# A change to a kernel

A Trainium2 kernel in raw Bass. Each change is traced through the code before it is run; then its result is given, and at the end why.

## The inputs

From the reference program:

~~~python
D_MODEL = 1024
BATCH = 1
SEQ = 512
DEPTH = 1
GLA_HEADS = 4
GLA_DK = 128
GLA_DV = 128
GLA_RANK = 16
GLA_TAU = 16.0
GLA_CHUNK = 64
CONV_CH = D_MODEL // 2
CONV_K = 3
SWA_Q_HEADS = 8
SWA_KV_HEADS = 2
SWA_HEAD_DIM = 64
SWA_WINDOW = 128
D_FF = 2816
FFN_CONV_K = 3
N_BRANCH = 3
EPS = 1e-6
MIX_SIZES = (
    GLA_HEADS * GLA_DK,
    GLA_HEADS * GLA_DK,
    GLA_HEADS * GLA_DV,
    GLA_HEADS * GLA_DV,
    GLA_RANK,
    CONV_CH,
    CONV_CH,
    CONV_CH,
    SWA_Q_HEADS * SWA_HEAD_DIM,
    SWA_KV_HEADS * SWA_HEAD_DIM,
    SWA_KV_HEADS * SWA_HEAD_DIM,
    N_BRANCH * D_MODEL,
)
D_IN_TOTAL = sum(MIX_SIZES)
N_META = 16
D_MIX = 2 * D_MODEL
HG_WIDTH = D_MIX // 2
HG_DK = 128
HG_HEADS = HG_WIDTH // 128
HG_DV = HG_WIDTH // HG_HEADS
HG_KEY = HG_HEADS * HG_DK
HG_CHUNK = 16
M2_WIDTH = D_MIX - HG_WIDTH
M2_HEADDIM = 64
M2_HEADS = M2_WIDTH // M2_HEADDIM
M2_STATE = 128
M2_GROUPS = 2
M2_HPG = M2_HEADS // M2_GROUPS
M2_GN = M2_GROUPS * M2_STATE
M2_CONV = 4
def setup_inputs(seed=0):
    out = dict(first_inputs(seed))
    for name, value in second_inputs(seed + 1).items():
        if name != "x":
            out[name + "_2"] = value
    return out
def setup_inputs(seed=0):
    import zlib
    import numpy as np
    out = dict(_drawn_inputs(seed))
    spreads = {}
    factors = {'gla_b_alpha': 8.0,
     'gla_norm_g': 7.108,
     'swa_sinks': 8.0,
     'g_ffn': 3.373,
     'hg_lb_logits_2': 8.0,
     'hg_norm_w_2': 3.248,
     'm2_conv_b_2': 3.42,
     'm2_d_2': 2.761,
     'ffn_conv_b_2': 4.798}
    for name, (base, spread) in spreads.items():
        noise = np.random.default_rng([zlib.crc32(name.encode()), seed]).standard_normal(out[name].shape)
        drawn = base * np.exp(spread * noise) if base else spread * noise
        out[name] = jnp.asarray(drawn.astype(out[name].dtype))
    for name, factor in factors.items():
        out[name] = (out[name] * factor).astype(out[name].dtype)
    return out
~~~

## The kernel

This version passes the check below. Parts that the changes do not touch are left out, as marked.

~~~python
from contextlib import ExitStack
import numpy as np
import concourse.bass as bass
from concourse import mybir
ALU = mybir.AluOpType
ACT = mybir.ActivationFunctionType
AXX = mybir.AxisListType.X
F32 = mybir.dt.float32
F32R = mybir.dt.float32r
I32 = mybir.dt.int32
P = 128
D = 1024
KD = D // P
SEQ = 512
META = 16
T2 = META + SEQ
BLK = 128
NBLK = SEQ // BLK
BANK = 512
EPS = 1e-6
GLA_H, GLA_C, GLA_RANK, GLA_TAU = 4, 64, 16, 16.0
SWA_G, SWA_T, SWA_HD, SWA_W = 2, 4, 64, 128
# ... lines 23 to 26 left out
M2_T, M2_H, M2_G, M2_P = 8, 16, 2, 64
# ... lines 28 to 30 left out
PER = 8
RAW = 3
SPL = 3
AHEAD = SPL - 1
def plan():
    groups = []
    def full(kind, n, matrix, col, op="u", k=KD, k0=0):
        groups.append((kind, n, [(matrix, k0 + i, col, op, i) for i in range(k)]))
# ... lines 39 to 47 left out
    full("sk", 0, "w_in", o["sk"])
    full("sv", 0, "w_in", o["sv"])
    for t in range(SWA_T):
        full("sq", t, "w_in", (o["sq"] + t * SWA_HD, o["sq"] + (t + SWA_T) * SWA_HD))
    for t in range(CONV_T):
        for name in ("cc", "cx", "cb"):
            full(name, t, "w_in", o[name] + t * P)
    for m in range(KD):
        for br, matrix in enumerate(("w_gla_o", "w_conv_o", "w_swa_o")):
            full("gate", (m, br), "w_in", o["gates"] + br * D + m * P)
            full("y", (m, br), matrix, m * P, "y%d" % br, 4)
    for m in range(KD):
        full("wo", m, "w_o", m * P, "m")
    for j in range(FT):
        full("up", (j, 0), "w_up", j * P)
        full("up", (j, 1), "w_up", FF + j * P)
    for m in range(KD):
        full("down", m, "w_down", m * P, "a", FT)
    first2 = len(groups)
    hq, hf, hi, hg, mz, mx, mb, mc, dt = 0, 1024, 2048, 3072, 4096, 5120, 6144, 6400, 6656
    for h in range(HG_H):
        full("hf", h, "w_in_2", hf + h * P)
        full("hq", h, "w_in_2", hq + h * P)
        full("hi", h, "w_in_2", hi + h * P)
        full("hg", h, "w_in_2", hg + h * P)
    full("dt", 0, "w_in_2", dt)
    for g in range(M2_G):
        full("mb", g, "w_in_2", mb + g * P)
    for g in range(M2_G):
        full("mc", g, "w_in_2", mc + g * P)
# ... lines 78 to 85 stand in the diff
        full("up2", (j, 0), "ffn_w_up_2", j * P)
        full("up2", (j, 1), "ffn_w_up_2", FF + j * P)
    for m in range(KD):
        full("down2", m, "ffn_w_down_2", m * P, "a", FT)
    return groups, first2
GROUPS, FIRST2 = plan()
NG = len(GROUPS)
FIRST_UNIT = [0]
for _g in GROUPS:
    FIRST_UNIT.append(FIRST_UNIT[-1] + len(_g[2]))
UNITS = [u for g in GROUPS for u in g[2]]
SLABS = -(-len(UNITS) // PER)
GROUP_OF = {(k, i): n for n, (k, i, _) in enumerate(GROUPS)}
ENDS = sorted({FIRST_UNIT[g + 1] - 1 for g in range(NG)}
              | {min(PER * (s + 1), len(UNITS)) - 1 for s in range(SLABS)})
END_NO = {u: n + 1 for n, u in enumerate(ENDS)}
def group_end(g):
    return END_NO[FIRST_UNIT[g + 1] - 1]
def slab_end(s):
    return END_NO[min(PER * (s + 1), len(UNITS)) - 1]
# ... lines 106 to 108 left out
TURN = []
_used = [0] * (SLOTS1 + SLOTS2)
for _n in range(NG):
    TURN.append(_used[slot_of(_n)])
    _used[slot_of(_n)] += 1
LAST1 = [max(n for n in range(FIRST2) if slot_of(n) == s) for s in range(SLOTS1)]
def columns(g):
    kind = GROUPS[g][0]
    if g < FIRST2 or kind == "down2":
        return META, T2
    return (USED, T2) if kind in ("oh", "om", "up2") else (0, T2)
def base_of(g):
    n = columns(g)[1] - columns(g)[0]
    if g < FIRST2:
        return slot_of(g) * BANK
    first = 2 * BANK * (slot_of(g) - SLOTS1)
# ... lines 125 to 131 stand in the diff
                  ("m2convb", 12), ("dt_bias", 1), ("a_log", 1), ("m2d", 8), ("m2norm", 8), ("norm2", 8), ("g_final", 8),
                  ("fconv2", 6 * FT), ("fconvb2", 2 * FT), ("final", 8), ("eps", 1)):
    PCOL[_name] = NPAR
    NPAR += _n
def schedule():
    after = {g: [] for g in range(NG)}
    def put(kind, idx, *what):
        after[GROUP_OF[(kind, idx)]].extend(what)
    for n, names, heads, tail in (
        (0, ("gq", "gk", "gv", "gr"), GLA_H, (("sk", 0), ("sv", 0), ("sq", 0), ("sq", 1))),
        (GLA_H, ("hf", "hq", "hi", "hg"), HG_H, (("dt", 0), ("mb", 0), ("mb", 1), ("mc", 0))),
    ):
        for h in range(heads):
            at = [(k, h + 1) for k in names] if h + 1 < heads else tail
            put(names[3], h, ("prep", n + h))
            nxt = [(k, h + 2) for k in names] if h + 2 < heads else tail if h + 2 == heads else (
                ("sq", 2) if n == 0 else ("mc", 1),)
# ... lines 149 to 152 left out
            for stage, where in zip("abcd", at):
                put(*where, ("head_" + stage, n + h))
    for g in after:
        after[g].sort(key=lambda s: s[0] == "prep")
    put("sq", 3, ("swa_v", 0))
    fill = [(n, t) for t in range(CONV_T) for n in ("cc", "cx", "cb")]
    stages = [(s, 2 * b + g) for b in range(NBLK) for g in range(SWA_G) for s in ("swa_a", "swa_b", "swa_c")]
    for n, st in enumerate(stages):
        put(*fill[min(n // 2, len(fill) - 1)], st)
    for kind, which in (("wo", "g_ffn"), ("down", "norm1"), ("om", "norm2"), ("down2", "final")):
        for k in range(KD):
            put(kind, k, ("square", (which, k)))
        put(kind, KD - 1, ("norm", which))
    put("down", KD - 1, ("bounds", 0))
    put("hf", 0, ("second_start", 0))
    put("hq", 0, ("second_start", 1))
    put("mx", 0, ("ssm_dt", 0), ("ssm_bc", 0))
# ... lines 170 to 185 stand in the diff
        steps.extend(after[g])
    return steps
STEPS = schedule()
NORMS = ["g_mix", "g_ffn", "norm1", "norm2", "final"]
TILE_NO = {}
for _kind, _i in STEPS:
# ... lines 192 to 194 left out
    if _kind == "ssm_norm":
        _new = [("v2", 4 * _i + t) for t in range(4)]
    if _kind == "group":
# ... lines 198 to 203 left out
BOTH = ("gr", "hg", "hf", "hq", "up", "up2", "mx", "mb", "mc", "mz")
PART_NO = {g: n + 1 for n, g in enumerate(g for g in range(NG) if GROUPS[g][0] in BOTH)}
def m2_channel(kind, i):
    return i + {"mx": 0, "mb": M2_T, "mc": M2_T + M2_G}[kind]
def norm_columns(which):
    return {"norm2": (USED, T2)}.get(which, (META, T2))
def program(nc, weights, xT, metaT, params, consts, cmask, w_alpha, outT):
    with ExitStack() as ctx:
# ... lines 212 to 215 left out
        ps = ctx.enter_context(nc.psum_tensor("ps", [P, 8, BANK], F32))
        pf = ps[:].rearrange("p b n -> p (b n)")
# ... lines 218 to 225 left out
        ones = sb("ones", [P, P])
# ... lines 227 to 229 left out
        full = sb("full", [P, 2, T2])
# ... lines 231 to 235 left out
        def pc(name, i=0, rows=P):
            return par[0:rows, PCOL[name] + i:PCOL[name] + i + 1]
        def carve(arena):
            at = [0]
            def take(*shape, at_=None):
                n = int(np.prod(shape))
                a = at[0] if at_ is None else at_
                at[0] = max(at[0], a + n)
                v = arena[:, a:a + n]
                if len(shape) == 2:
                    v = v.rearrange("p (a b) -> p a b", b=shape[1])
                if len(shape) == 3:
                    v = v.rearrange("p (a b c) -> p a b c", b=shape[1], c=shape[2])
                return v
            return take, at
        s1 = ExitStack()
        y_hi = sb("y_hi", [P, 12, SEQ], F32R, s1)
        y_lo = sb("y_lo", [P, 12, SEQ], F32R, s1)
        s1a = ExitStack()
        arena1 = sb("arena1", [P, 27 * SEQ + 64], F32, s1a)
        s1a.close()
        m_hi = sb("m_hi", [P, KD, SEQ], F32R, s1)
        m_lo = sb("m_lo", [P, KD, SEQ], F32R, s1)
        mrg = sb("mrg", [P, 5, SEQ], F32, s1)
        s1.close()
        s2 = ExitStack()
        a_hi = sb("a_hi", [P, FT, SEQ], F32R, s2)
        a_lo = sb("a_lo", [P, FT, SEQ], F32R, s2)
        ffn = sb("ffn", [P, 7, SEQ], F32, s2)
        s2.close()
# ... lines 266 to 272 stand in the diff
        ge = take(4, SEQ)
        gt1, gt2, gcum = take(SEQ), take(SEQ), take(SEQ)
        g_qE, g_kE = take(SEQ), take(SEQ)
        g_kZ, g_qZ = take(NBLK, BLK), take(NBLK, BLK)
        g_kL, g_qB = take(NBLK, 64), take(NBLK, 64)
        qf1, kf1, vf1 = take(SEQ), take(SEQ), take(SEQ)
        g_attn, g_ktok, g_vtok, g_state = (take(NBLK, BLK) for _ in range(4))
        g_o, g_osq, g_or = take(SEQ), take(SEQ), take(SEQ)
        g_gate = take(2, SEQ)
        ga_sb, wal = take(SEQ), take(GLA_H * P)
        g_D, negb = take(NBLK), take(GLA_H)
        off = {"ge": 0, "gt1": 4 * SEQ, "gt2": 5 * SEQ, "gcum": 6 * SEQ, "qE": 7 * SEQ, "kZ": 9 * SEQ,
               "kL": 11 * SEQ, "qf": 12 * SEQ, "kf": 13 * SEQ, "attn": 15 * SEQ, "o": 19 * SEQ}
        s_q = take(SWA_T, SEQ, at_=off["ge"])
        s_k, s_vf = take(SEQ, at_=off["gt1"]), take(SEQ, at_=off["gt2"])
        s_vtok = take(NBLK, P, at_=off["gcum"])
        s_L = take(SWA_T, 256, at_=off["qE"])
        s_P = take(SWA_T, 256, at_=off["kZ"])
        s_PT = take(SWA_T, 2, BLK, at_=off["attn"])
        s_small = take(8, SWA_T, at_=off["kL"])
        c_c = take(SEQ, at_=off["qf"])
        c_u = take(SEQ + 2, at_=off["kf"])
        c_y, c_a = take(SEQ, at_=off["o"]), take(SEQ, at_=off["o"] + SEQ)
        take, at = carve(arena2[:, :])
# ... lines 297 to 313 left out
        m_bc = take(4, T2, at_=0)
        dt_t, ac_t, sp1, sp2 = (take(T2, at_=(4 + i) * T2) for i in range(4))
        cv = take(2, T2, at_=8 * T2)
        m_cols = take(2, NBLK, M2_H, at_=10 * T2)
        m_colm = take(2, M2_H, at_=10 * T2 + 2 * NBLK * M2_H)
        m_a = take(1, at_=10 * T2 + 2 * NBLK * M2_H + 2 * M2_H)
        m_al = take(2, NBLK, at_=10 * T2 + 2 * NBLK * M2_H + 2 * M2_H + 8)
        m_dte = take(2, NBLK, at_=10 * T2 + 2 * NBLK * M2_H + 2 * M2_H + 24)
        m_dec = take(2, NBLK, at_=10 * T2 + 2 * NBLK * M2_H + 2 * M2_H + 32)
        m_dtm = take(2, at_=10 * T2 + 2 * NBLK * M2_H + 2 * M2_H + 40)
        o2 = 12 * T2
        m_y = take(M2_T, T2, at_=o2)
        o2 += M2_T * T2
        m_bt = take(2, NBLK, P, at_=o2)
        m_btm = take(2, P, at_=o2 + 8 * P)
        m_cb = take(2, NBLK, BLK, at_=o2 + 10 * P)
        m_cbm = take(2, META, at_=o2 + 18 * P)
        o2 += 18 * P + 2 * META
        m_x = take(2, T2, at_=o2)
        o2 += 2 * T2
        m_er = take(2, T2, at_=o2)
        o2 += 2 * T2
# ... lines 336 to 344 stand in the diff
        x_in = [sem(f"x_in{i}") for i in range(KD // 2)]
        w_in = [sem(f"w_in{i}") for i in range(RAW)]
        w_hi_ok, w_lo_ok, unit_end = sem("w_hi_ok"), sem("w_lo_ok"), sem("unit_end")
        acc_free = [sem(f"acc_free{i}") for i in range(SLOTS1 + SLOTS2)]
        dve_chain, act_chain, zeroed = sem("dve_chain"), sem("act_chain"), sem("zeroed")
# ... lines 350 to 355 left out
        act_part, silu_ok, f_ok = sem("act_part"), sem("silu_ok"), sem("f_ok")
        negb_ok, lbd_ok, lbe_ok, lb_ok = sem("negb_ok"), sem("lbd_ok"), sem("lbe_ok"), sem("lb_ok")
        pa_ok, sp_ok, cum_ok, exp_ok, ready = (sem(x) for x in ("pa_ok", "sp_ok", "cum_ok", "exp_ok", "ready"))
        st_a, st_b, st_c, st_d = sem("st_a"), sem("st_b"), sem("st_c"), sem("st_d")
        attn_ok, tok_ok, state_ok, o_ok, r_ok = (sem(x) for x in ("attn_ok", "tok_ok", "state_ok", "o_ok", "r_ok"))
        sw_s, sw_m, sw_e, sw_p, sw_t, sw_pt, sw_o = (sem(f"swa_{x}") for x in
                                                     ("scores", "max", "exp", "prob", "turned", "probT", "out"))
# ... lines 363 to 369 stand in the diff
            return pf[0:rows, base_of(g):base_of(g) + c1 - c0]
        def product_done(eng, g):
            eng.wait_ge(unit_end, group_end(g))
        def evacuated(eng, g):
            eng.wait_ge(acc_free[slot_of(g)], TURN[g] + 1)
        def sums(which):
            c0, c1 = norm_columns(which)
            first = 7 * BANK if c1 - c0 <= BANK else 7 * BANK - (c1 - c0) // 2
            return first, c1 - c0
        def residual_ready(eng, which, k):
            if which == "g_mix":
                eng.wait_ge(x_in[k // 2], 16)
            else:
                evacuated(eng, GROUP_OF[({"g_ffn": "wo", "norm1": "down", "norm2": "om", "final": "down2"}[which], k)])
# ... lines 384 to 386 left out
        def _(sp):
# ... lines 388 to 391 left out
            for s in range(SLABS):
                if s >= RAW:
                    sp.wait_ge(w_lo_ok, s - RAW + 1)
                n = min(PER, len(UNITS) - PER * s) * UNIT
# ... lines 396 to 400 left out
                    sp.dma_start(h_res[:, :, 0:META], metaT.rearrange("(k p) t -> p k t", p=P)).then_inc(meta_in, 16)
            out_v = outT.rearrange("(k p) t -> p k t", p=P)
            for k in range(KD):
                sp.wait_ge(out_ok, k + 1)
                sp.dma_start(out_v[:, k, :], h_res[:, k, META:T2]).then_inc(out_done, 16)
# ... lines 406 to 416 stand in the diff
                return nc.tensor.matmul(out, lhsT, rhs, start=start, stop=stop)
            def turn(out, x):
                k = x.shape[0]
                return nc.tensor.transpose(out, x, ident[0:k, 0:k])
            def group(g):
                kind, idx, units = GROUPS[g]
                c0, c1 = columns(g)
                if TURN[g]:
                    evacuated(pe, [k for k in range(g) if slot_of(k) == slot_of(g)][-1])
                elif g >= FIRST2:
                    for k in LAST1:
                        evacuated(pe, k)
                rows = {"ga": GLA_RANK, "dt": M2_H}.get(kind, P)
                out = acc(g, rows)
                for n, (_, _, _, op, i) in enumerate(units):
                    u = FIRST_UNIT[g] + n
                    s, w = u // PER, UNIT * (u % PER)
                    if n == 0 or u % PER == 0:
                        pe.wait_ge(w_lo_ok, s + 1)
                    if op == "u":
                        hi, lo = u_hi[:, i, c0:c1], u_lo[:, i, c0:c1]
                        which = "g_mix" if g < GROUP_OF[("up", (0, 0))] else "g_ffn" if g < FIRST2 else (
                            "norm2" if kind == "up2" else "norm1")
                        pe.wait_ge(u_lo_ok, KD * NORMS.index(which) + i + 1)
                    elif op[0] == "y":
# ... lines 442 to 452 left out
                    else:
                        hi, lo = v_hi[:, i, c0:c1], v_lo[:, i, c0:c1]
                        pe.wait_ge(tile_lo, TILE_NO[("v" if kind == "oh" else "v2", i)])
# ... lines 456 to 475 left out
            def prep(n):
                if n < GLA_H:
# ... lines 478 to 482 left out
                    mm(ps[:, 7, :], wal[0:GLA_RANK, n * P:(n + 1) * P], ga_sb[0:GLA_RANK, :]).then_inc(pa_ok, 1)
# ... lines 484 to 524 left out
            def head_c(n):
                gla = n < GLA_H
                vt, at_, st, qz = (g_vtok, g_attn, g_state, g_qZ) if gla else (h_vtok, h_attn, h_state, qz2)
# ... lines 528 to 574 left out
            def swa_c(n):
# ... lines 576 to 580 left out
                for t in range(SWA_T):
                    js = range(1 if b == 0 else 0, 2)
                    for j in js:
                        last = mm(ps[lo, 3, t * BLK:(t + 1) * BLK], s_vtok[:, b - 1 + j, lo], s_PT[:, t, j, :],
                                  start=(j == js[0]), stop=(j == 1))
                last.then_inc(sw_o, 1)
            S = ssm_sem
# ... lines 588 to 596 left out
            def ssm_bc(g):
                pe.wait_ge(S["x"], 2 * M2_G if g else 2 * M2_G)
# ... lines 599 to 602 left out
                for b in range(NBLK):
                    cols = slice(META + b * BLK, META + (b + 1) * BLK)
                    turn(ps[:, 4, b * P:(b + 1) * P], m_bc[:, g, cols])
                    mm(ps[:, 5, b * P:(b + 1) * P], m_bc[:, g, cols], m_bc[:, 2 + g, cols])
                turn(ps[0:META, 7, 0:128], m_bc[:, g, 0:META])
                mm(ps[0:META, 7, 128:144], m_bc[:, g, 0:META], m_bc[:, 2 + g, 0:META]).then_inc(S["bct"], 1)
            def ssm_a(t):
                pe.wait_ge(S["x"], 2 * M2_G + t + 1)
                if t == 0:
                    pe.wait_ge(S["bt"], M2_G)
                    pe.wait_ge(S["cb"], M2_G)
# ... lines 614 to 619 stand in the diff
                    mm(ps[0:META, 7, 16 * i:16 * i + 16], pick[:, 0:META], ac_t[0:M2_H, 0:META])
                for b in range(NBLK):
                    turn(ps[:, 6, b * P:(b + 1) * P], m_x[:, t % 2, META + b * BLK:META + (b + 1) * BLK])
                turn(ps[0:META, 7, 32:160], m_x[:, t % 2, 0:META]).then_inc(S["A"], 1)
# ... lines 624 to 632 stand in the diff
                pe.wait_ge(S["attn"], t + 1)
                for i in range(2):
# ... lines 635 to 654 stand in the diff
                      "ssm_a": ssm_a, "ssm_b": ssm_b, "ssm_c": ssm_c, "ssm_sum": ssm_sum}
            for kind, i in STEPS:
                if kind in stages:
                    stages[kind](i)
        @block.scalar
        def _(act):
            chain = [0]
            table = [None]
            def f(out, in_, func, **k):
                if func in (ACT.Tanh, ACT.Sigmoid, ACT.Silu):
                    table[0] = func
                return nc.scalar.activation(out, in_, func, **k)
# ... lines 667 to 670 left out
            def link(ins):
                chain[0] += 1
                ins.then_inc(act_chain, 1)
                act.wait_ge(act_chain, chain[0])
            split = [0]
            def split_weights(g):
                until = min(SLABS, (FIRST_UNIT[g + 1] - 1) // PER + AHEAD + 1)
                for s in range(split[0], until):
                    n = min(PER, len(UNITS) - PER * s) * UNIT
# ... lines 680 to 683 left out
                split[0] = max(split[0], until)
            conv_no = [0]
            def group(g):
                split_weights(g)
                kind, i, _ = GROUPS[g]
                free = acc_free[slot_of(g)]
# ... lines 690 to 693 left out
                if kind == "ga":
                    f(ga_sb[0:GLA_RANK, :], x[0:GLA_RANK, :], ACT.Copy).then_inc(free, 1)
                elif kind == "gq":
                    if i:
                        act.wait_ge(ready, i)
                    f(qf1, x, ACT.Copy, scale=float(P) ** -0.5).then_inc(free, 1)
                elif kind == "gk":
                    f(kf1, x, ACT.Copy).then_inc(free, 1)
                elif kind in ("gv", "hi"):
# ... lines 703 to 705 left out
                    f(vf1 if kind == "gv" else vf2, x, ACT.Copy).then_inc(free, 1)
                elif kind in ("gr", "hg"):
# ... lines 708 to 710 left out
                    f(gate, x, ACT.Tanh, scale=0.5).then_inc(act_part, 1)
                elif kind in ("hf", "hq"):
# ... lines 713 to 715 left out
                    f((f2 if kind == "hf" else q2)[i % 2], x, ACT.Tanh, scale=0.5).then_inc(act_part, 1)
                elif kind == "sk":
                    act.wait_ge(ready, GLA_H)
                    f(s_k, x, ACT.Copy).then_inc(free, 1)
                elif kind == "sv":
                    f(s_vf, x, ACT.Copy).then_inc(free, 1)
                elif kind == "sq":
                    f(s_q[:, i, :], x, ACT.Copy, scale=float(SWA_HD) ** -0.5).then_inc(free, 1)
                elif kind == "cc":
# ... lines 725 to 728 left out
                    f(c_c, x, ACT.Copy).then_inc(free, 1)
                elif kind == "gate":
# ... lines 731 to 736 left out
                    f(mrg[:, 3 * ((3 * m + br) % 2), :], x, ACT.Sigmoid).then_inc(free, 1)
                elif kind in ("up", "up2"):
# ... lines 739 to 744 left out
                    if kind == "up":
                        f(dst, x, ACT.Identity, scale=pc("fconv", 3 * c + 2)).then_inc(act_part, 1)
                    else:
                        f(dst, x[:, META - USED:], ACT.Identity, scale=pc("fconv2", 3 * c + 2),
                          bias=pc("fconvb2", c)).then_inc(act_part, 1)
                    if half:
                        evacuated(act, g - 1)
                        f(ffn[:, 4 + j % 2, :], ffn[:, (j % 2) * 2, :], ACT.Silu).then_inc(silu_ok, 1)
                elif kind == "dt":
                    act.wait_ge(ready, GLA_H + HG_H)
                    b = pc("dt_bias", rows=M2_H)
                    exp_ln()
                    y = x[0:M2_H, :]
                    f(m_a[0:M2_H, :], pc("a_log", rows=M2_H), ACT.Exp)
                    link(f(sp1[0:M2_H, :], y, ACT.Abs, bias=b))
                    f(dt_t[0:M2_H, :], y, ACT.Relu, bias=b).then_inc(free, 1)
                    link(f(sp1[0:M2_H, :], sp1[0:M2_H, :], ACT.Exp, scale=-1.0))
                    f(sp1[0:M2_H, :], sp1[0:M2_H, :], ACT.Ln, bias=ones[0:M2_H, 0:1]).then_inc(ssm_sem["dt"], 1)
                elif kind in ("mb", "mc", "mx"):
# ... lines 764 to 766 left out
                    if n:
                        act.wait_ge(ssm_sem["x"], n)
                    f(cv[:, 0, :], x, ACT.Identity, scale=pc("m2conv", 4 * c + 3), bias=pc("m2convb", c))\
                        .then_inc(act_part, 1)
                    evacuated(act, g)
# ... lines 772 to 781 stand in the diff
            def square(which_k):
                which, k = which_k
                i = NORMS.index(which)
                residual_ready(act, which, k)
                c0, c1 = norm_columns(which)
# ... lines 787 to 789 left out
                f(full[:, k % 2, 0:n] if k else r_bc[:, 0:n], h_res[:, k, c0:c1], ACT.Square).then_inc(sq_ok, 1)
                if which == "norm1":
                    if k >= 3:
                        act.wait_ge(sq2_added, k - 2)
                    f(ffn[:, 1 + k % 2 if k else 0, :], h_res[:, k, c0:c1], ACT.Square, scale=pc("g_final", k))\
                        .then_inc(sq2_ok, 1)
                    if k == 0:
                        act.wait_ge(meta_in, 16)
                        f(ffn[:, 3, 0:KD * META].rearrange("p (k t) -> p k t", t=META), h_res[:, :, 0:META],
                          ACT.Square).then_inc(meta_sq, 1)
            def norm(which):
# ... lines 801 to 809 left out
                if which == "norm1":
                    r1, t = e2[:, 0, META:T2], e2[:, 1, META:T2]
                    root(r1, pf[:, first:first + n], D).then_inc(first_rstd, 1)
# ... lines 813 to 815 left out
                    f(r_bc[:, :], r_bc[:, :], ACT.Exp, scale=-0.5).then_inc(rstd_ok, 1)
                    c0, n = 0, T2
                else:
                    root(r_bc[:, 0:n], pf[:, first:first + n], D).then_inc(rstd_ok, 1)
                if which != "final":
                    for k in range(KD):
                        act.wait_ge(u_full, KD * i + k + 1)
                        f(u_hi[:, k, c0:c1], full[:, k % 2, 0:n], ACT.Copy).then_inc(u_hi_ok, 1)
            def bounds(_):
                act.wait_ge(lbd_ok, 1)
                f(lb, lb, ACT.Exp).then_inc(lbe_ok, 1)
            def prep(n):
                exp_ln()
                if n < GLA_H:
# ... lines 830 to 836 left out
                    f(gt2, x, ACT.Relu, scale=-1.0, bias=negb[:, n:n + 1]).then_inc(sp_ok, 1)
# ... lines 838 to 842 left out
                    f(ge[:, 3, :], gcum, ACT.Exp, scale=-s).then_inc(exp_ok, 1)
                else:
                    act.wait_ge(f_ok, n - GLA_H + 1)
                    f(lf2, f2[n % 2], ACT.Ln).then_inc(sp_ok, 1)
# ... lines 847 to 849 left out
                    f(h_mid, h_mid, ACT.Exp).then_inc(exp_ok, 1)
# ... lines 851 to 887 left out
            def swa_a(n):
# ... lines 889 to 897 left out
                f(s_small[:, 4, :], s_small[:, 2, :], ACT.Exp).then_inc(sw_e, 1)
            def swa_b(n):
# ... lines 900 to 903 left out
                f(s_PT[:, :, j:, :], pf[:, 6 * BANK:8 * BANK].rearrange("p (t j c) -> p t j c", j=2, c=BLK)[:, :, j:, :],
                  ACT.Copy).then_inc(sw_pt, 1)
            S = ssm_sem
            def ssm_dt(_):
                act.wait_ge(S["turned"], 1)
                f(m_cols, ps[:, 7, 0:128].rearrange("p (a b h) -> p a b h", a=2, b=NBLK), ACT.Copy)
                f(m_colm[0:META], ps[0:META, 7, 128:160].rearrange("p (a h) -> p a h", a=2), ACT.Copy)\
                    .then_inc(S["cols"], 1)
            def ssm_bc(g):
# ... lines 913 to 915 left out
                f(m_bt[:, g], ps[:, 4, :].rearrange("p (b t) -> p b t", t=P), ACT.Copy)
                act.wait_ge(S["cb"], g + 1)
                f(m_btm[0:META, g, :], ps[0:META, 7, 0:128], ACT.Copy).then_inc(S["bt"], 1)
            def ssm_a(t):
                act.wait_ge(S["A"], t + 1)
                for i in range(2):
                    f(m_er[:, i, META:T2], ps[:, 4 + i, :], ACT.Exp)
                    ends = ps[:, 4 + i, :].rearrange("p (b t) -> p b t", t=BLK)[:, :, BLK - 1]
                    f(m_al[:, i, :], ends, ACT.Copy)
                    last = f(m_dec[:, i, :], ends, ACT.Exp)
                last.then_inc(S["row"], 1)
                act.wait_ge(S["diff"], t + 1)
                f(m_at, m_at, ACT.Exp)
# ... lines 929 to 942 stand in the diff
                    stages[kind](i)
        @block.vector
        def _(dve):
            chain = [0]
            V = nc.vector
            S = ssm_sem
            def link(ins):
                chain[0] += 1
                ins.then_inc(dve_chain, 1)
                dve.wait_ge(dve_chain, chain[0])
            def tt(out, a, b, op):
                return V.tensor_tensor(out, a, b, op)
            def mul(out, a, b):
                return V.tensor_tensor(out, a, b, ALU.mult)
            def half_mul(out, a, b):
                return V.scalar_tensor_tensor(out=out, in0=a, scalar=0.5, in1=b, op0=ALU.mult, op1=ALU.mult)
            def madd(out, a, s, b):
                return V.scalar_tensor_tensor(out=out, in0=a, scalar=s, in1=b, op0=ALU.mult, op1=ALU.add)
            def twice_silu(out, th, x):
                return V.scalar_tensor_tensor(out=out, in0=th, scalar=1.0, in1=x, op0=ALU.add, op1=ALU.mult)
# ... lines 963 to 965 left out
            def group(g):
                kind, i, _ = GROUPS[g]
                free = acc_free[slot_of(g)]
                x = acc(g)
                if kind in BOTH:
                    dve.wait_ge(act_part, PART_NO[g])
                elif kind in ("y", "wo", "down", "oh", "om", "down2", "cx", "cb"):
                    product_done(dve, g)
                if kind in ("gr", "hg"):
                    gate = (g_gate if kind == "gr" else h_gate)[:, i % 2, :]
                    twice_silu(gate, gate, x).then_inc(free, 1)
                elif kind == "hf":
                    V.tensor_scalar(f2[i % 2], f2[i % 2], lb1[:, i:i + 1], lb[:, i:i + 1], ALU.mult, ALU.add).then_inc(free, 1)
                    dve.wait_ge(free, TURN[g] + 1)
                    V.tensor_scalar(k2, f2[i % 2], -1.0, 1.0, ALU.mult, ALU.add).then_inc(f_ok, 1)
                elif kind == "hq":
                    twice_silu(q2[i % 2], q2[i % 2], x).then_inc(free, 1)
                elif kind == "cx":
# ... lines 984 to 986 left out
                    mul(c_u[:, 2:], x, c_c).then_inc(free, 1)
                    dve.wait_ge(free, TURN[g] + 1)
# ... lines 989 to 991 left out
                elif kind == "cb":
                    mul(c_a, x, c_y).then_inc(free, 1)
                    dve.wait_ge(free, TURN[g] + 1)
                    parts(y_hi[:, GLA_H + i, :], y_lo[:, GLA_H + i, :], c_a)
                elif kind == "y":
# ... lines 997 to 999 left out
                    mul(mrg[:, 2 if br else 1, :], x, gate).then_inc(free, 1)
                    dve.wait_ge(free, TURN[g] + 1)
# ... lines 1002 to 1005 left out
                elif kind in ("wo", "down", "oh", "om", "down2"):
                    c0, c1 = columns(g)
                    tile = h_res[:, i, c0:c1]
                    tt(tile, x, tile, ALU.add).then_inc(free, 1)
                elif kind in ("up", "up2"):
# ... lines 1011 to 1013 left out
                    if kind == "up":
                        link(madd(dst[:, 1:], x[:, 0:SEQ - 1], pc("fconv", 3 * c + 1), dst[:, 1:]))
                        madd(dst[:, 2:], x[:, 0:SEQ - 2], pc("fconv", 3 * c), dst[:, 2:]).then_inc(free, 1)
                    else:
                        o = META - USED
                        link(madd(dst, x[:, o - 1:o - 1 + SEQ], pc("fconv2", 3 * c + 1), dst))
                        madd(dst, x[:, o - 2:o - 2 + SEQ], pc("fconv2", 3 * c), dst).then_inc(free, 1)
                    if half:
                        dve.wait_ge(free, TURN[g] + 1)
                        dve.wait_ge(silu_ok, j + 1 + (0 if kind == "up" else FT + M2_T + 2 * M2_G))
                        link(mul(ffn[:, 6, :], ffn[:, 4 + j % 2, :], dst))
                        parts(a_hi[:, j, :], a_lo[:, j, :], ffn[:, 6, :])
                elif kind == "dt":
# ... lines 1027 to 1029 left out
                    link(tt(dt_t[r, :], dt_t[r, :], sp1[r, :], ALU.add))
                    link(V.tensor_scalar(sp2[r, :], dt_t[r, :], m_a[r, 0:1], None, ALU.mult))
                    V.tensor_tensor_scan(ac_t[r, :], seg128[r, :], sp2[r, :], 0.0, ALU.mult, ALU.add)\
                        .then_inc(S["cum"], 1)
                elif kind in ("mb", "mc", "mx"):
                    c = m2_channel(kind, i)
                    dst = cv[:, 0, :]
                    link(madd(dst[:, 1:], x[:, 0:T2 - 1], pc("m2conv", 4 * c + 2), dst[:, 1:]))
                    link(madd(dst[:, 2:], x[:, 0:T2 - 2], pc("m2conv", 4 * c + 1), dst[:, 2:]))
                    madd(dst[:, 3:], x[:, 0:T2 - 3], pc("m2conv", 4 * c), dst[:, 3:]).then_inc(free, 1)
                    dve.wait_ge(silu_ok, FT + {"mb": 0, "mc": M2_G, "mx": 2 * M2_G}[kind] + i + 1)
                    out = {"mb": m_bc[:, i % 2, :], "mc": m_bc[:, 2 + i % 2, :], "mx": m_x[:, i % 2, :]}[kind]
# ... lines 1042 to 1052 stand in the diff
                c0, c1 = norm_columns(which)
                n = c1 - c0
                if (which, k) == ("g_mix", 0):
                    V.memset(ones[:, :], 1.0).then_inc(zeroed, 1)
                if k:
                    dve.wait_ge(sq_ok, KD * i + k + 1)
                    tt(r_bc[:, 0:n], r_bc[:, 0:n], full[:, k % 2, 0:n], ALU.add).then_inc(sq_added, 1)
                if which == "norm1" and k:
                    dve.wait_ge(sq2_ok, k + 1)
                    tt(ffn[:, 0, :], ffn[:, 0, :], ffn[:, 1 + k % 2, :], ALU.add).then_inc(sq2_added, 1)
                if which == "norm1" and k == 0:
                    dve.wait_ge(meta_sq, 1)
                    V.tensor_reduce(ffn[:, 4, 0:META], ffn[:, 3, 0:KD * META].rearrange("p (k t) -> p t k", t=META),
                                    AXX, ALU.add).then_inc(meta_sum, 1)
                    mul(gain1[:, :], par[:, PCOL["g_final"]:PCOL["g_final"] + KD],
                        par[:, PCOL["norm1"]:PCOL["norm1"] + KD])
            def norm(which):
# ... lines 1070 to 1075 left out
                if two:
                    r1, t = e2[:, 0, META:T2], e2[:, 1, META:T2]
                    dve.wait_ge(first_rstd, 1)
                    link(mul(t, ps[:, 6, :], r1))
                    mul(t, t, r1).then_inc(scaled_sum, 1)
                    dve.wait_ge(rstd_ok, i + 1)
                    link(mul(r_bc[:, META:T2], r_bc[:, META:T2], r1))
# ... lines 1083 to 1096 left out
                if which == "final":
                    for k in range(KD):
                        scaled(h_res[:, k, c0:c1], k, pc(which, k), slice(c0, c1), r_bc[:, 0:n]).then_inc(out_ok, 1)
# ... lines 1100 to 1111 left out
            def bounds(_):
# ... lines 1113 to 1118 left out
                tt(lb, lb, lb1, ALU.add).then_inc(lb_ok, 1)
# ... lines 1120 to 1131 left out
            def bc(v, n):
                return v.unsqueeze(len(v.shape)).broadcast_to(tuple(v.shape) + (n,))
            def prep(n):
                if n < GLA_H:
# ... lines 1136 to 1142 left out
                    tt(e[2], cum, bc(cum[:, :, GLA_C - 1], GLA_C), ALU.subtract).then_inc(cum_ok, 1)
# ... lines 1144 to 1160 left out
                    mul(g_qZ[:, :, GLA_C:], g_qB, bc(d[:, :, 0], GLA_C)).then_inc(ready, 1)
# ... lines 1162 to 1166 left out
                tt(whole[:, :, 0:HG_S], whole[:, :, 0:HG_S], bc(h_mid, HG_S), ALU.subtract).then_inc(cum_ok, 1)
# ... lines 1168 to 1228 left out
            def swa_a(n):
# ... lines 1230 to 1244 left out
                mul(s_P[:, :, c0:], s_P[:, :, c0:], bc(s_small[:, 5, :], 256 - c0)).then_inc(sw_p, 1)
            def swa_c(n):
                b, g = n // SWA_G, n % SWA_G
                rows = slice(SWA_HD * g, SWA_HD * (g + 1))
# ... lines 1249 to 1252 left out
                tt(y_lo[rows, 8:12, b * BLK:(b + 1) * BLK], x, hi, ALU.subtract).then_inc(sw_lo, 1)
# ... lines 1254 to 1256 left out
            def ssm_bc(g):
# ... lines 1258 to 1262 left out
            def ssm_a(t):
                g, h0 = t // 4, 2 * t
                rm = slice(0, META)
# ... lines 1266 to 1268 left out
                for i in range(2):
                    for b in range(NBLK):
                        V.tensor_scalar(m_at[:, i, b, :], ps[:, 4 + i, b * BLK:(b + 1) * BLK],
                                        m_cols[:, 0, b, h0 + i:h0 + i + 1], 0.0, ALU.subtract, ALU.min)
                    V.tensor_scalar(m_atm[rm, i, :], ps[rm, 7, 16 * i:16 * i + 16], m_colm[rm, 0, h0 + i:h0 + i + 1],
                                    0.0, ALU.subtract, ALU.min)
                    tt(m_dtm[rm, i:i + 1], ps[rm, 7, 16 * i + 15:16 * i + 16], m_colm[rm, 0, h0 + i:h0 + i + 1],
                       ALU.subtract)
                tt(m_dte, m_al, m_cols[:, 0, :, h0:h0 + 2].rearrange("p b i -> p i b"), ALU.subtract)\
                    .then_inc(S["diff"], 1)
                for i in range(2):
                    mul(m_er[:, i, META:T2], m_er[:, i, META:T2], m_bc[:, 2 + g, META:T2])
# ... lines 1281 to 1293 stand in the diff
                    last = mul(m_atm[rm, i, :], m_atm[rm, i, :], m_cbm[rm, g, :])
                last.then_inc(S["attn"], 1)
            def ssm_b(t):
                dve.wait_ge(S["B"], t + 1)
                link(V.tensor_copy(m_st[:, 0, :], ps[:, 7, 160:288]))
                for b in range(NBLK - 1):
                    for i in range(2):
                        c = slice(M2_P * i, M2_P * (i + 1))
                        last = madd(m_st[:, b + 1, c], m_st[:, b, c], m_dec[:, i, b:b + 1],
                                    ps[:, 6, b * P + M2_P * i:b * P + M2_P * (i + 1)])
                    if b < NBLK - 2:
                        link(last)
                last.then_inc(S["state"], 1)
            def ssm_c(t):
# ... lines 1308 to 1324 stand in the diff
                    stages[kind](i)
def constants():
    c = np.zeros((P, 416 + 2 * T2 + SEQ), np.float32)
    c[:, 0:128] = np.eye(P)
    i, j = np.arange(P)[:, None], np.arange(2 * SWA_W)[None, :]
# ... lines 1330 to 1335 left out
    c[:, 416 + 2 * T2:] = (np.arange(SEQ) % GLA_C != 0)
    mask = (np.arange(P)[:, None] <= np.arange(P)[None, :]).astype(np.int32)
    return c, mask
def lay_out(a):
# ... lines 1340 to 1347 left out
    w = np.zeros((SLABS, P, PER * UNIT), np.float32)
    for u, (name, k, col, _, _) in enumerate(UNITS):
# ... lines 1350 to 1352 left out
        w[u // PER, :, UNIT * (u % PER):UNIT * (u % PER) + m.shape[1]] = m
    p = np.zeros((P, NPAR), np.float32)
    def put(name, v):
        p[:, PCOL[name]:PCOL[name] + v.shape[1]] = v
# ... lines 1357 to 1390 left out
~~~

## The check

Each version is built for the chip and then run in the instruction-level simulator with its race detector on. The run must end, and the outputs must be finite and agree with the reference within bounds. A version can fail by a data race, a semaphore race, a deadlock, NaN or inf, wrong values, a read of memory that it has not written, or a refusal by the build. The simulator fills memory that was never written with NaN and refuses most reads of bytes that still belong to an earlier tile.

## Change 1, to the kernel above

~~~diff
--- before.py
+++ after.py
@@ -78,8 +78,9 @@
     for t in range(M2_T):
         full("mx", t, "w_in_2", mx + t * P)
         full("oh", t, "w_out_2", t * P, "v")
-    for t in range(M2_T):
-        full("mz", t, "w_in_2", mz + t * P)
+        if t:
+            full("mz", t - 1, "w_in_2", mz + (t - 1) * P)
+    full("mz", M2_T - 1, "w_in_2", mz + (M2_T - 1) * P)
     for m in range(KD):
         full("om", m, "w_out_2", m * P, "v", KD, KD)
     for j in range(FT):
@@ -125,7 +126,6 @@
     return first if n <= BANK else first + BANK - n // 2
 def halves(n):
     return [(0, n)] if n <= BANK else [(0, n // 2), (n // 2, n)]
-SSM_SUM = 6 * BANK - T2 // 2
 PCOL, NPAR = {}, 0
 for _name, _n in (("g_mix", 8), ("g_ffn", 8), ("b_alpha", 4), ("gla_norm", 4), ("conv", 12), ("sinks", 8),
                   ("fconv", 6 * FT), ("norm1", 8), ("lb0", 8), ("lb1", 8), ("hg_norm", 8), ("m2conv", 48),
@@ -170,16 +170,13 @@
     put("oh", 0, ("ssm_bc", 1))
     for t in range(M2_T):
         put("oh", t, ("ssm_a", t))
-        if t + 1 < M2_T:
-            put("mx", t + 1, ("ssm_b", t))
-            after[GROUP_OF[("oh", t + 1)]].insert(0, ("ssm_c", t))
-        else:
-            put("mz", 0, ("ssm_b", t))
-            put("mz", 1, ("ssm_c", t))
-    for t in range(M2_T):
-        put("mz", min(t + 1, M2_T - 1), ("ssm_sum", t))
-        if t % 4 == 3:
-            put("mz", min(t + 1, M2_T - 1), ("ssm_norm", t // 4))
+    put("mx", 1, ("ssm_b", 0), ("ssm_c", 0))
+    for t in range(1, M2_T):
+        put("mz", t - 1, ("ssm_gate", t - 1), ("ssm_b", t))
+        if t == 5:
+            put("mx", t + 1, ("ssm_sum", 0))
+        put(*(("mx", t + 1) if t + 1 < M2_T else ("mz", t)), ("ssm_c", t))
+    put("mz", M2_T - 1, ("ssm_gate", M2_T - 1), ("ssm_norm", 0), ("ssm_sum", 1), ("ssm_norm", 1))
     steps = [("square", ("g_mix", k)) for k in range(KD)] + [("norm", "g_mix")]
     for g in range(NG):
         steps.append(("group", g))
@@ -266,7 +263,7 @@
         s3 = ExitStack()
         v_hi = sb("v_hi", [P, KD, T2], F32R, s3)
         v_lo = sb("v_lo", [P, KD, T2], F32R, s3)
-        N3 = 18144
+        N3 = 18400
         arena2 = sb("arena2", [P, N3], F32, s3)
         s3.close()
         take, at = carve(arena1[:, :])
@@ -336,9 +333,12 @@
         m_at = take(2, NBLK, BLK, at_=o2)
         m_atm = take(2, META, at_=o2 + 8 * BLK)
         o2 += 8 * BLK + 2 * META
-        m_xt = take(3, NBLK, P, at_=o2)
-        m_xtm = take(3, P, at_=o2 + 12 * P)
-        o2 += 15 * P
+        m_xt = take(2, NBLK, P, at_=o2)
+        m_xtm = take(2, P, at_=o2 + 8 * P)
+        o2 += 10 * P
+        m_z = take(2, T2, at_=6 * T2)
+        m_sq = take(2, T2, at_=o2)
+        o2 += 2 * T2
         m_st = take(NBLK, P, at_=11 * T2)
         assert max(o2, hg_end) <= N3, (o2, hg_end, N3)
         par_in, meta_in, alpha_in = sem("par_in"), sem("meta_in"), sem("alpha_in")
@@ -363,7 +363,7 @@
         sv_t, sv_ok, sw_hi, sw_lo = sem("sv_turned"), sem("sv_ok"), sem("swa_hi"), sem("swa_lo")
         ssm_sem = {x: sem("ssm_" + x) for x in
                    ("a0", "dt", "cum", "turned", "cols", "bct", "bt", "cb", "x", "A", "row", "diff", "exp", "alast",
-                    "dte", "xt", "attn", "ce", "B", "state", "C", "y", "sq", "sum", "r", "n")}
+                    "dte", "xt", "attn", "ce", "B", "state", "C", "y", "gated", "sq", "added", "sum", "r")}
         block = ctx.enter_context(nc.Block())
         def acc(g, rows=P):
             c0, c1 = columns(g)
@@ -406,11 +406,28 @@
             sp.wait_ge(out_done, 16 * KD)
         @block.gpsimd
         def _(pool):
-            for s in range(SLABS):
+            def slab(s):
                 n = min(PER, len(UNITS) - PER * s) * UNIT
                 pool.wait_ge(w_hi_ok, s + 1)
                 nc.gpsimd.tensor_tensor(w_lo[:, s % SPL, 0:n], w_raw[:, s % RAW, 0:n], w_hi[:, s % SPL, 0:n],
                                         ALU.subtract).then_inc(w_lo_ok, 1)
+            def ssm_gate(t):
+                if t % 4 == 0:
+                    return
+                pool.wait_ge(ssm_sem["sq"], t + 1)
+                if t % 4 > 1:
+                    pool.wait_ge(ssm_sem["added"], 3 * (t // 4) + t % 4 - 1)
+                total = m_sq[:, t // 4, :]
+                nc.gpsimd.tensor_tensor(total, total, m_z[:, t % 2, :], ALU.add).then_inc(ssm_sem["added"], 1)
+            done = 0
+            for kind, i in STEPS:
+                if kind == "group":
+                    until = min(SLABS, (FIRST_UNIT[i + 1] - 1) // PER + AHEAD + 1)
+                    for s in range(done, until):
+                        slab(s)
+                    done = max(done, until)
+                elif kind == "ssm_gate":
+                    ssm_gate(i)
         @block.tensor
         def _(pe):
             def mm(out, lhsT, rhs, start=True, stop=True):
@@ -614,6 +631,8 @@
                 else:
                     pe.wait_ge(S["y"], t)
                     pe.wait_ge(S["state"], t)
+                if t == 6:
+                    pe.wait_ge(S["r"], 1)
                 for i in range(2):
                     pick = ident[0:M2_H, 2 * t + i:2 * t + i + 1].broadcast_to((M2_H, P))
                     mm(ps[:, 4 + i, :], pick, ac_t[0:M2_H, META:T2])
@@ -624,9 +643,9 @@
             def ssm_b(t):
                 g = t // 4
                 pe.wait_ge(S["xt"], t + 1)
-                mm(ps[:, 7, 160:288], m_btm[0:META, g, :], m_xtm[0:META, 2, :])
+                mm(ps[:, 7, 160:288], m_btm[0:META, g, :], m_xtm[0:META, 1, :])
                 for b in range(NBLK - 1):
-                    last = mm(ps[:, 6, b * P:(b + 1) * P], m_bt[:, g, b, :], m_xt[:, 2, b, :])
+                    last = mm(ps[:, 6, b * P:(b + 1) * P], m_bt[:, g, b, :], m_xt[:, 1, b, :])
                 last.then_inc(S["B"], 1)
             def ssm_c(t):
                 pe.wait_ge(S["state"], t + 1)
@@ -635,20 +654,16 @@
                     rows = slice(M2_P * i, M2_P * (i + 1))
                     for b in range(NBLK):
                         out = ps[rows, 4, b * P:(b + 1) * P]
-                        mm(out, m_xt[:, 1, b, rows], m_at[:, i, b, :], stop=False)
+                        mm(out, m_xt[:, 0, b, rows], m_at[:, i, b, :], stop=False)
                         mm(out, m_st[:, b, rows], m_er[:, i, META + b * BLK:META + (b + 1) * BLK], start=False)
-                    last = mm(ps[rows, 7, 288:304], m_xtm[0:META, 1, rows], m_atm[0:META, i, :])
+                    last = mm(ps[rows, 7, 288:304], m_xtm[0:META, 0, rows], m_atm[0:META, i, :])
                 last.then_inc(S["C"], 1)
-            def ssm_sum(t):
-                pe.wait_ge(S["sq"], t + 1)
-                if t == 0:
-                    pe.wait_ge(S["state"], M2_T)
-                if t == 4:
-                    pe.wait_ge(S["r"], 1)
-                for a, b in halves(T2):
-                    last = mm(pf[:, SSM_SUM + a:SSM_SUM + b], ones[:, :], cv[:, t % 2, a:b],
-                              start=(t % 4 == 0), stop=(t % 4 == 3))
-                last.then_inc(S["sum"], 1)
+            def ssm_sum(g):
+                pe.wait_ge(S["added"], 3 * (g + 1))
+                pe.wait_ge(S["attn"], 6 if g == 0 else M2_T)
+                pe.wait_ge(S["state"], 6 if g == 0 else M2_T)
+                mm(ps[:, 5, :], ones[:, :], m_sq[:, g, META:T2])
+                mm(ps[:, 6, 384:400], ones[:, :], m_sq[:, g, 0:META]).then_inc(S["sum"], 1)
             stages = {"norm": norm, "group": group, "prep": prep, "head_a": head_a, "head_b": head_b,
                       "head_c": head_c, "head_d": head_d, "swa_v": lambda _: swa_v(), "swa_a": swa_a,
                       "swa_b": swa_b, "swa_c": swa_c, "ssm_dt": lambda _: ssm_dt(), "ssm_bc": ssm_bc,
@@ -772,10 +787,8 @@
                     f(cv[:, 1, :], cv[:, 0, :], ACT.Tanh, scale=0.5).then_inc(silu_ok, 1)
                 elif kind == "mz":
                     if i >= 2:
-                        act.wait_ge(ssm_sem["sum"], i - 1)
-                    else:
-                        act.wait_ge(ssm_sem["x"], 2 * M2_G + M2_T)
-                    f(cv[:, i % 2, :], x, ACT.Tanh, scale=0.5).then_inc(act_part, 1)
+                        act.wait_ge(ssm_sem["added"], 3 * ((i - 2) // 4) + (i - 2) % 4)
+                    f(m_z[:, i % 2, :], x, ACT.Tanh, scale=0.5).then_inc(act_part, 1)
             def root(out, x, n):
                 link(f(out, x, ACT.Ln, scale=1.0 / n, bias=pc("eps")))
                 return f(out, out, ACT.Exp, scale=-0.5)
@@ -929,14 +942,20 @@
                 f(m_atm[0:META], m_atm[0:META], ACT.Exp)
                 f(m_dte, m_dte, ACT.Exp)
                 f(m_dtm[0:META, :], m_dtm[0:META, :], ACT.Exp).then_inc(S["exp"], 1)
-            def ssm_norm(g):
+            def ssm_gate(t):
+                act.wait_ge(S["gated"], t + 1)
+                out = m_z[:, t % 2, :] if t % 4 else m_sq[:, t // 4, :]
+                f(out, m_y[:, t, :], ACT.Square).then_inc(S["sq"], 1)
+            def ssm_sum(g):
                 exp_ln()
-                act.wait_ge(S["sum"], 4 * g + 4)
-                act.wait_ge(S["C"], M2_T)
-                root(m_er[:, g, :], pf[:, SSM_SUM:SSM_SUM + T2], SEQ).then_inc(S["r"], 1)
+                act.wait_ge(S["sum"], g + 1)
+                r = m_sq[:, g, :]
+                f(r[:, META:T2], ps[:, 5, :], ACT.Ln, scale=1.0 / SEQ, bias=pc("eps"))
+                link(f(r[:, 0:META], ps[:, 6, 384:400], ACT.Ln, scale=1.0 / SEQ, bias=pc("eps")))
+                f(r, r, ACT.Exp, scale=-0.5).then_inc(S["r"], 1)
             stages = {"square": square, "norm": norm, "bounds": bounds, "group": group, "prep": prep, "head_a": head_a, "head_c": head_c,
                       "head_d": head_d, "swa_v": swa_v, "swa_a": swa_a, "swa_b": swa_b, "ssm_dt": ssm_dt,
-                      "ssm_bc": ssm_bc, "ssm_a": ssm_a, "ssm_norm": ssm_norm}
+                      "ssm_bc": ssm_bc, "ssm_a": ssm_a, "ssm_gate": ssm_gate, "ssm_sum": ssm_sum}
             for kind, i in STEPS:
                 if kind in stages:
                     nc.scalar.drain()
@@ -1042,11 +1061,8 @@
                     link(twice_silu(out, cv[:, 1, :], dst))
                     V.tensor_scalar(out, out, 0.5, None, ALU.mult).then_inc(S["x"], 1)
                 elif kind == "mz":
-                    z = cv[:, i % 2, :]
+                    z = m_z[:, i % 2, :]
                     twice_silu(z, z, x).then_inc(free, 1)
-                    dve.wait_ge(free, TURN[g] + 1)
-                    link(half_mul(m_y[:, i, :], m_y[:, i, :], z))
-                    mul(z, m_y[:, i, :], m_y[:, i, :]).then_inc(S["sq"], 1)
             def square(which_k):
                 which, k = which_k
                 i = NORMS.index(which)
@@ -1281,13 +1297,13 @@
                 xt = ps[:, 6, :].rearrange("p (b i d) -> p b i d", b=NBLK, i=2)
                 xtm = ps[rm, 7, 32:160].rearrange("p (i d) -> p i d", i=2)
                 split = "p b (i d) -> p b i d"
-                mul(m_xt[:, 1].rearrange(split, i=2), xt, bc(m_cols[:, 1, :, h0:h0 + 2], M2_P))
-                mul(m_xtm[rm, 1, :].rearrange("p (i d) -> p i d", i=2), xtm, bc(m_colm[rm, 1, h0:h0 + 2], M2_P))
+                mul(m_xt[:, 0].rearrange(split, i=2), xt, bc(m_cols[:, 1, :, h0:h0 + 2], M2_P))
+                mul(m_xtm[rm, 0, :].rearrange("p (i d) -> p i d", i=2), xtm, bc(m_colm[rm, 1, h0:h0 + 2], M2_P))
                 dve.wait_ge(S["exp"], t + 1)
                 mul(m_dte, m_dte, m_cols[:, 1, :, h0:h0 + 2].rearrange("p b i -> p i b"))
                 link(mul(m_dtm[rm, :], m_dtm[rm, :], m_colm[rm, 1, h0:h0 + 2]))
-                mul(m_xt[:, 2].rearrange(split, i=2), xt, bc(m_dte.rearrange("p i b -> p b i"), M2_P))
-                mul(m_xtm[rm, 2, :].rearrange("p (i d) -> p i d", i=2), xtm, bc(m_dtm[rm, :], M2_P))\
+                mul(m_xt[:, 1].rearrange(split, i=2), xt, bc(m_dte.rearrange("p i b -> p b i"), M2_P))
+                mul(m_xtm[rm, 1, :].rearrange("p (i d) -> p i d", i=2), xtm, bc(m_dtm[rm, :], M2_P))\
                     .then_inc(S["xt"], 1)
                 for i in range(2):
                     mul(m_at[:, i], m_at[:, i], m_cb[:, g])
@@ -1308,17 +1324,22 @@
                 dve.wait_ge(S["C"], t + 1)
                 madd(m_y[:, t, META:T2], m_x[:, t % 2, META:T2], pc("m2d", t), ps[:, 4, :])
                 madd(m_y[:, t, 0:META], m_x[:, t % 2, 0:META], pc("m2d", t), ps[:, 7, 288:304]).then_inc(S["y"], 1)
+            def ssm_gate(t):
+                evacuated(dve, GROUP_OF[("mz", t)])
+                dve.wait_ge(S["y"], t + 1)
+                half_mul(m_y[:, t, :], m_y[:, t, :], m_z[:, t % 2, :]).then_inc(S["gated"], 1)
             def ssm_norm(g):
                 dve.wait_ge(S["r"], g + 1)
                 product_done(dve, GROUP_OF[("oh", KD - 1)])
                 for t in range(4 * g, 4 * g + 4):
                     y = m_y[:, t, :]
-                    link(V.scalar_tensor_tensor(out=y, in0=y, scalar=pc("m2norm", t), in1=m_er[:, g, :],
+                    link(V.scalar_tensor_tensor(out=y, in0=y, scalar=pc("m2norm", t), in1=m_sq[:, g, :],
                                                 op0=ALU.mult, op1=ALU.mult))
                     parts(v_hi[:, t, :], v_lo[:, t, :], y)
             stages = {"square": square, "norm": norm, "bounds": bounds, "second_start": second_start, "group": group, "prep": prep, "head_a": head_a, "head_b": head_b,
                       "head_d": head_d, "swa_a": swa_a, "swa_c": swa_c, "ssm_dt": ssm_dt,
-                      "ssm_bc": ssm_bc, "ssm_a": ssm_a, "ssm_b": ssm_b, "ssm_c": ssm_c, "ssm_norm": ssm_norm}
+                      "ssm_bc": ssm_bc, "ssm_a": ssm_a, "ssm_b": ssm_b, "ssm_c": ssm_c, "ssm_gate": ssm_gate,
+                      "ssm_norm": ssm_norm}
             for kind, i in STEPS:
                 if kind in stages:
                     V.drain()
~~~

### Trace

1. Hunks, in order.
   - `plan`: `mz t-1` now follows `oh t`, and `mz 7` follows `mz 6`.
   - `SSM_SUM` is removed.
   - `schedule`: new `ssm_gate` steps; `ssm_sum` moves to groups of four tiles.
   - `N3` goes from 18144 to 18400.
   - `m_xt`/`m_xtm` shrink from 3 slots to 2. `m_z` is placed at 6*T2 and `m_sq` at the tail.
   - Semaphores: `gated` and `added` in, `n` out.
   - Pool follows STEPS and adds squares into `m_sq`.
   - PE: `ssm_a` waits on `r` at t==6; slot renames; `ssm_sum` writes bank 5 and bank 6 columns 384:400.
   - ACT: new waits at `mz`; Square in the gate; Ln/Exp in `m_sq`.
   - DVE: `mz` group shortened; `ssm_gate` added; `ssm_norm` reads `m_sq`.

2. Group order is now mx0, oh0, mx1, oh1, mz0, mx2, oh2, mz1, ..., mx7, oh7, mz6, mz7, om. Stages:
   - first trips: oh0: bc1, a0; mx1: b0, c0; oh1: a1; mz0: gate0, b1; mx2: c1; oh2: a2;
   - middle: oh5: a5; mz4: gate4, b5; mx6: sum0, c5; oh6: a6; mz5: gate5, b6;
   - last: oh7: a7; mz6: gate6, b7; mz7: c7, gate7, norm0, sum1, norm1.
   
   Each gate t follows c t, since c t stands on mx t+1, before mz t; c7 precedes gate7 within mz7's list. The sort moves only `prep`.

3. Arena sizes, in words with T2=528. `m_y` starts at 6336 and ends at 10560. The B and CB parts add 2336: 12896. `m_x` ends at 13952, `m_er` at 15008, `m_at`/`m_atm` at 16064, `m_xt`/`m_xtm` (10*128) at 17344, and `m_sq` at 18400. That equals N3, so the assertion holds for o2; `hg_end` was at most 18144 already.

4. Does SBUF hold it? Region 3 is 33792+73600=107392 bytes per partition, against 104448 for region 2 and 104704 for region 1. It was already the largest at 106368, so the peak grows by 1024 bytes. The other allocations are left out, so the total cannot be formed and this stays a small open risk.

5. `m_z` covers 6*T2 to 8*T2, the bytes of `sp1` and `sp2`. Could dt work still read them when ACT writes Tanh of mz0? `sp1` is read by DVE's dt add, `sp2` by the scan. ACT's mx groups carry `act.wait_ge(ssm_sem["x"], n)`, met by later DVE work, before mz0. The printed lines show no later use of either.

6. Reuse of `m_z[i%2]`. The ACT waits on `added` are: i=2: 0, i=3: 1, i=4: 2, i=5: 3, i=6: 3, i=7: 4. Pool has incremented after gates 1,2,3,5,6,7, giving 1,2,3,4,5,6.
   - i=3 needs gate1's read: 1. i=4 needs gate2's: 2. i=5 needs gate3's: 3. i=7 needs gate5's: 4.
   - i=2 and i=6 follow gates 0 and 4, whose squares go to `m_sq`; DVE's read of z is covered by ACT's own `gated` wait.
   
   All counts agree.

7. Gate chain: DVE waits `evacuated` (the `free` increment of `twice_silu`) and `y` t+1, then multiplies and increments `gated`. ACT waits `gated` t+1 before Square writes z's bytes. Pool waits `sq` t+1, and for t%4>1 its own previous add: t=2 waits 1, t=3 waits 2, t=6 waits 4, t=7 waits 5. At t=1 and t=5 the total was written by ACT's earlier Square, covered by the same `sq` count through ACT's FIFO order. The operands are SBUF float32, legal on GpSimd.

8. Does Pool blocking in a gate starve weights? Before gate t, Pool has done slabs up to mz t's end plus two, the same `until` as `split_weights`. Gate t needs only c t and mz t. ACT's next splits come after ACT's own gate t, which releases Pool. SP waits `w_lo_ok` only for slabs three back. Every wait points to an earlier or same step, so no cycle appears. The last group gives `until = SLABS`.

9. PE `ssm_sum(0)`: waits `added` 3, `attn` 6, `state` 6. Bank 5 was last read by a5: DVE's differences, and ACT's exp, whose `exp` semaphore DVE awaits before `attn`. Bank 6 was last read by DVE xt and by b5, covered by `state` 6. b5 precedes this step on DVE, so both are reachable. No other engine can collide there. PE then runs c5, on banks 4 and 7. ACT reads banks 5 and 6 meanwhile; the next PE writer is a6, held by `if t == 6: pe.wait_ge(S["r"], 1)`. For `ssm_sum(1)`, `added` 6, `attn` 8 and `state` 8 cover the readers. Both matmuls are single, start=True, at most 512 columns and inside one bank.

10. ACT `ssm_sum`: Ln overwrites `m_sq[:, g, :]` after `sum`, so PE has finished reading it. The first Ln has no increment, but the link on the second covers it in a strict FIFO. The pieces 0:16 and 16:528 cover all columns. The scale 1/512 fits four tiles of 128 channels, and gates 4g..4g+3 are exactly the ones added.

11. Moved `ssm_c`/`ssm_b`.
    - `m_x[t%2]` is next written by mx t+2, while DVE c t stands on mx t+1.
    - `m_st` is rewritten by DVE b t+1, after DVE c t, which waited for `C`.
    - `m_er` and `m_at` are rewritten after A t+2, whose PE side waited `y` t+1.
    - `m_xt` slots 0 and 1 are rewritten by DVE a t+1, after c t, which itself follows b t on PE.
    - Bank 4 is rewritten by a t+1 after `y`.

12. Removed waits. ACT's `x` wait at mz protected `cv`, which mz no longer touches. Its `C` wait protected `m_er`, no longer the result buffer. `silu_ok` is not incremented by mz, so its totals hold. `PART_NO` follows group order, as ACT does. The slot helpers are computed from the new list.

13. `ssm_norm(0)` overwrites `m_y` after `r` 1, which follows ACT's squares 0..3; `ssm_norm(1)` after `r` 2, following all eight. `v_hi` is rewritten only after `product_done` of oh 7. In up2, `ffn` starts at arena2 word 14080 and touches `m_sq`, but up2 needs om, which needs those norms. Values: z holds 2*silu, halved once by `half_mul`.

14. No certain fault emerges. The remaining doubt is the unseen SBUF total and the omitted lines. The riskiest new access is the sum written into banks 5 and 6 between b5 and a6, closed by the `attn` and `state` waits of 6 before it and `pe.wait_ge(S["r"], 1)` after it. The forecast is a pass.

Verdict before the run: it passes the check (chance of passing: 84 in 100).

### Result

The version passed the check. It also gave the right result on a Trainium2 chip.

## Why change 1 passed

A near version failed with a data race:

~~~text
PsumBankConflict: PSUM bank conflict (core 0): DVE READ(ps) and the earlier PE WRITE(ps) both use PSUM bank 7, partitions 0-31, and nothing orders them: the earlier instruction is PE instruction #6889 and engine DVE is only synchronized with PE instructions through #6887.
Prior Instruction I-10327 :  PE Matmult out=[dt.float32@ps_set+3888:[[4096, 128], [1, 16]]] in=[dt.float32@arena2_set+17344:[[18400, 128], [1, 16]], dt.float32@ones_set:[[128, 128], [1, 128]]] start_tensor_calc=True stop_tensor_calc=True tile_size=(128, 128) tile_position=(0, 0)  update:S[ssm_sum]++1
[cut]
~~~

From that version to this one:

~~~diff
--- before.py
+++ after.py
@@ -175,5 +175,5 @@
         put("mz", t - 1, ("ssm_gate", t - 1), ("ssm_b", t))
         if t == 5:
-            put("mz", t - 1, ("ssm_sum", 0))
+            put("mx", t + 1, ("ssm_sum", 0))
         put(*(("mx", t + 1) if t + 1 < M2_T else ("mz", t)), ("ssm_c", t))
     put("mz", M2_T - 1, ("ssm_gate", M2_T - 1), ("ssm_norm", 0), ("ssm_sum", 1), ("ssm_norm", 1))
@@ -662,7 +662,7 @@
                 pe.wait_ge(S["added"], 3 * (g + 1))
                 pe.wait_ge(S["attn"], 6 if g == 0 else M2_T)
-                pe.wait_ge(S["y"], 5 if g == 0 else M2_T)
+                pe.wait_ge(S["state"], 6 if g == 0 else M2_T)
                 mm(ps[:, 5, :], ones[:, :], m_sq[:, g, META:T2])
-                mm(ps[:, 7, 304:320], ones[:, :], m_sq[:, g, 0:META]).then_inc(S["sum"], 1)
+                mm(ps[:, 6, 384:400], ones[:, :], m_sq[:, g, 0:META]).then_inc(S["sum"], 1)
             stages = {"norm": norm, "group": group, "prep": prep, "head_a": head_a, "head_b": head_b,
                       "head_c": head_c, "head_d": head_d, "swa_v": lambda _: swa_v(), "swa_a": swa_a,
@@ -952,5 +952,5 @@
                 r = m_sq[:, g, :]
                 f(r[:, META:T2], ps[:, 5, :], ACT.Ln, scale=1.0 / SEQ, bias=pc("eps"))
-                link(f(r[:, 0:META], ps[:, 7, 304:320], ACT.Ln, scale=1.0 / SEQ, bias=pc("eps")))
+                link(f(r[:, 0:META], ps[:, 6, 384:400], ACT.Ln, scale=1.0 / SEQ, bias=pc("eps")))
                 f(r, r, ACT.Exp, scale=-0.5).then_inc(S["r"], 1)
             stages = {"square": square, "norm": norm, "bounds": bounds, "group": group, "prep": prep, "head_a": head_a, "head_c": head_c,
~~~

The place easiest to break is `ssm_sum(0)`, which PE issues after `ssm_b(5)` and before `ssm_c(5)`. In `ssm_b(5)` DVE reads bank 7 with `V.tensor_copy(m_st[:, 0, :], ps[:, 7, 160:288])` and then bank 6 up to column 384. Only its last `madd` increments `state`.

The near version wrote `ps[:, 7, 304:320]` after waits for `added` 3, `attn` 6 and `y` 5. None of these follows DVE's `ssm_b(5)`. The message fits: offset 3888 is 7*512+304, and the input at word 17344 is `m_sq[:, 0, 0:META]`. DVE is synchronized through #6887, likely the matmul that increments `B`. The second sum matmul, #6889, is two instructions later. The DVE read is likely that copy; its id is cut off.

The passing version writes `ps[:, 6, 384:400]` after `pe.wait_ge(S["state"], 6 if g == 0 else M2_T)`, which covers DVE's reads of banks 6 and 7. Bank 6 also keeps ACT's Ln away from `ssm_c(5)`, which writes banks 4 and 7. A `state` wait alone would leave that ACT read unordered with PE in bank 7 (not run). `pe.wait_ge(S["r"], 1)` holds `ssm_a(6)` until ACT has read banks 5 and 6.

The rule, in the message and the PSUM skill page, goes by bank and quadrant; disjoint columns do not help.

The trace in hindsight. The forecast was right. Step 9 decided it: it named `state` 6 for bank 6, `attn` 6 for bank 5, banks 4 and 7 for c5, and the `r` wait before a6. Recounted: the arena ends at 17344+1056=18400, the regions are 107392, 104448 and 104704 bytes, and the `added` waits are 0, 1, 2, 3, 3, 4. The message's 17344 and 18400 confirm step 3. The pass settles step 4's SBUF doubt. Step 5 rested partly on left-out lines for later uses of `sp1` and `sp2`; the pass showed no fault there.

To carry over. When a new PSUM result is placed in unused columns of a shared bank, list every other engine's reads and writes of that whole bank from the stage before to the stage after. For each, find the semaphore that its last access, or a later compute instruction of the same engine, increments.
